# A change to a kernel

A Trainium2 kernel in raw Bass. Each change is traced through the code before it is run; then its result is given, and at the end why.

## The inputs

From the reference program:

~~~python
D_MODEL = 1024
BATCH = 1
SEQ = 512
DEPTH = 1
DEC_BATCH = 8
DEC_SEQ = 4
PAST_LEN = 4096
PAGE_SIZE = 128
MLSTM_WIDTH = D_MODEL // 2
MLSTM_HEADS = 4
MLSTM_DK = MLSTM_WIDTH // MLSTM_HEADS
MLSTM_DV = MLSTM_WIDTH // MLSTM_HEADS
CONV_WIDTH = D_MODEL - MLSTM_WIDTH
CONV_KERNEL = 31
CONV_GROUPS = 8
MIX_WIDTH = MLSTM_WIDTH + CONV_WIDTH
CHUNK = 64
IN_COLS = 4 * MLSTM_WIDTH + 2 * MLSTM_HEADS + 2 * CONV_WIDTH
PEER_HEADS = 8
N_KEYS = 128
N_EXPERTS = N_KEYS * N_KEYS
PEER_TOPK = 16
PEER_KEY_DIM = 256
PEER_HALF = PEER_KEY_DIM // 2
PEER_BLOCK = 256
EPS = 1e-6
kernel_name = 'hymba_mlstm_conformer_peer_step'
_drawn_inputs = setup_inputs
def setup_inputs(seed: int = 0) -> dict:
    key = jax.random.key(seed)
    ks = jax.random.split(key, 24)
    f32 = jnp.float32
    nrm = lambda k, s: jax.random.normal(k, s, dtype=f32)
    x_prompt = nrm(ks[0], (BATCH, SEQ, D_MODEL))
    x_sample = nrm(ks[1], (DEC_BATCH, DEC_SEQ, D_MODEL))
    state_C = 0.1 * nrm(ks[2], (DEPTH, DEC_BATCH, MLSTM_HEADS, MLSTM_DK, MLSTM_DV))
    state_n = 0.5 * nrm(ks[3], (DEPTH, DEC_BATCH, MLSTM_HEADS, MLSTM_DK))
    state_m = nrm(ks[4], (DEPTH, DEC_BATCH, MLSTM_HEADS))
    state_conv = 0.5 * nrm(ks[5], (DEPTH, DEC_BATCH, CONV_KERNEL - 1, CONV_WIDTH))
    norm_mix = 1.0 + 0.02 * nrm(ks[6], (DEPTH, D_MODEL))
    w_in = nrm(ks[7], (DEPTH, D_MODEL, IN_COLS)) * D_MODEL ** -0.5
    b_i = 0.1 * nrm(ks[8], (DEPTH, MLSTM_HEADS))
    b_f = 3.0 + 0.5 * nrm(ks[9], (DEPTH, MLSTM_HEADS))
    b_gates = jnp.concatenate([b_i, b_f], axis=-1)
    w_dw = nrm(ks[10], (DEPTH, CONV_KERNEL, CONV_WIDTH)) * CONV_KERNEL ** -0.5
    b_dw = 0.02 * nrm(ks[11], (DEPTH, CONV_WIDTH))
    gn_gain = 1.0 + 0.02 * nrm(ks[12], (DEPTH, CONV_WIDTH))
    gn_bias = 0.02 * nrm(ks[13], (DEPTH, CONV_WIDTH))
    w_out = nrm(ks[14], (DEPTH, MIX_WIDTH, D_MODEL)) * MIX_WIDTH ** -0.5
    norm_ffn = 1.0 + 0.02 * nrm(ks[15], (DEPTH, D_MODEL))
    w_query = nrm(ks[16], (DEPTH, D_MODEL, PEER_HEADS * PEER_KEY_DIM)) * D_MODEL ** -0.5
    keys1 = nrm(ks[17], (DEPTH, PEER_HEADS, N_KEYS, PEER_HALF)) * PEER_HALF ** -0.5
    keys2 = nrm(ks[18], (DEPTH, PEER_HEADS, N_KEYS, PEER_HALF)) * PEER_HALF ** -0.5
    u_experts = nrm(ks[19], (DEPTH, N_EXPERTS, D_MODEL)) * D_MODEL ** -0.5
    v_experts = 0.1 * nrm(ks[20], (DEPTH, N_EXPERTS, D_MODEL))
    norm_final = 1.0 + 0.02 * nrm(ks[21], (D_MODEL,))
    return {'x_prompt': x_prompt, 'x_sample': x_sample,
            'state_C': state_C, 'state_n': state_n, 'state_m': state_m, 'state_conv': state_conv,
            'norm_mix': norm_mix, 'w_in': w_in, 'b_gates': b_gates, 'w_dw': w_dw, 'b_dw': b_dw,
            'gn_gain': gn_gain, 'gn_bias': gn_bias, 'w_out': w_out, 'norm_ffn': norm_ffn,
            'w_query': w_query, 'keys1': keys1, 'keys2': keys2, 'u_experts': u_experts,
            'v_experts': v_experts, 'norm_final': norm_final}
def setup_inputs(seed=0):
    import zlib
    import numpy as np
    out = dict(_drawn_inputs(seed))
    spreads = {}
    factors = {'b_dw': 3.539, 'gn_gain': 5.921, 'gn_bias': 7.27, 'norm_ffn': 8.0, 'norm_final': 2.741}
    for name, (base, spread) in spreads.items():
        noise = np.random.default_rng([zlib.crc32(name.encode()), seed]).standard_normal(out[name].shape)
        drawn = base * np.exp(spread * noise) if base else spread * noise
        out[name] = __import__('jax').numpy.asarray(drawn.astype(out[name].dtype))
    for name, factor in factors.items():
        out[name] = (out[name] * factor).astype(out[name].dtype)
    return out
~~~

## The kernel

This version passes the check below. Parts that the changes do not touch are left out, as marked.

~~~python
import concourse.bass as bass
from concourse import mybir
from contextlib import ExitStack
D = 1024
KC = D // 128
SEQ, NB, NT = 512, 8, 4
NS = NB * NT
H = 4
CC = 4
TAPS = 31
HIST = TAPS - 1
QC = 16
PH = 8
TOPK = 16
PICKS = PH * TOPK
# ... lines 16 to 19 left out
CAND, FAR = 50, 42
PAIRS_NEAR = [(0, 1, 0, 8, 0)] + PAIRS[1:-1]
PAIRS_FAR = [(0, 1, 8, 8, 8)] + PAIRS[-1:]
ROWS = [NS, 128, 128, 128, 128]
GROUPS = [(1,), (2, 3, 4, 0)]
COL = [384, 0, 0, 128, 256]
WIDTH = [128, 384 + NS]
PROMPT_W = [128, 384]
MAX_W, MAX_P = 384 + NS, 384
# ... lines 29 to 33 left out
ORDER = [1, 2, 0, 3, 4]
EO = [ORDER.index(t) for t in range(5)]
SECOND_SUM = (2, 3)
Y_AT = {1: 2}
N_IN, N_OUT = 24, 8
N_W = N_IN + N_OUT + QC
EARLY = 4
# ... lines 41 to 47 left out
HEADS = [[*range(PH)], [*range(EARLY, PH), *range(EARLY)]]
# ... lines 49 to 57 left out
PART = 32
N_PICK = [PICKS * NS // 128] + [PICKS] * 4
FIRST = [sum(N_PICK[s] for s in ORDER[:EO[t]]) for t in range(5)]
TOTAL = sum(N_PICK)
N_PART = TOTAL // PART
# ... lines 63 to 68 left out
WIDER_AT = FIRST[2] + 3 * PART
JOIN_AT = [("v", 3), ("u", 18)] + [("u", WIDER_AT)] * 12
def plan_gathers():
    plan, u = [], 0
    for n in range(0, TOTAL, 4):
        while u < min(TOTAL, n + LEAD) and not (u in LATE_PICKS and n < u):
# ... lines 75 to 78 left out
LATE_PICKS = [FIRST[2]]
# ... lines 80 to 89 left out
        times, before = taken.get(slot, (0, None))
# ... lines 91 to 94 left out
PLACE = place_gathers()
N_SLOTS = RING + len(JOIN_AT)
def tile_of(n):
    return next(t for t in range(5) if FIRST[t] <= n < FIRST[t] + N_PICK[t])
def order_of_banks():
# ... lines 100 to 104 left out
    def outputs(g):
# ... lines 106 to 110 left out
        for head in HEADS[g]:
            jobs.extend((kind, g, c) for kind in ("query", "score") for c in (2 * head, 2 * head + 1))
    inputs(0)
    project(0, 0, 4)
    jobs += [("gates", 0), ("gffn",)]
    project(0, 4, 16)
    jobs += [("mean", "first", 0), ("cols", 1)]
    project(0, 16, 18)
    jobs.append(("kTr", 1))
    project(0, 18, 20)
    jobs.append(("var", "first", 0))
    project(0, 20, 22)
    jobs += [("dens", 1), ("mean", "first", 1)]
    project(0, 22, 24)
    jobs += [("var", "first", 1), ("hT", 1)]
    outputs(0)
    def early(head):
        jobs.extend((kind, 2, c) for kind in ("query", "score") for c in (2 * head, 2 * head + 1))
    inputs(1)
    jobs.append(("gates", 1))
    project(1, 0, 12)
    jobs.append(("conv", 1, 0))
    project(1, 12, 14)
    jobs.append(("conv", 1, 1))
    project(1, 14, 16)
    jobs.append(("cols", 2))
    project(1, 16, 18)
    jobs += [("conv", 1, 2), ("kTr", 2), ("state", 2)]
    project(1, 18, 20)
    jobs += [("mean", "rest", 0), ("conv", 1, 3), ("mean", "rest", 1)]
    project(1, 20, 21)
    jobs.append(("mean", "rest", 2))
    project(1, 21, 22)
    jobs += [("mean", "rest", 3), ("var", "rest", 0)]
    project(1, 22, 23)
    jobs.append(("var", "rest", 1))
    project(1, 23, 24)
    jobs += [("var", "rest", 2), ("dens", 2), ("var", "rest", 3), ("hT", 2)]
    jobs.extend(("early", j) for j in range(6))
    jobs.append(("mean", "sample", 0))
    jobs.extend(("early", j) for j in range(6, N_OUT))
    jobs += [("var", "sample", 0), ("x2T", 2, 0), ("x2T", 2, 1)]
    early(0)
    jobs.append(("cols", 3))
    early(1)
    jobs += [("kTr", 3), ("state", 3), ("dens", 3)]
    early(2)
    jobs += [("hT", 3), ("cols", 4)]
    early(3)
    jobs += [("kTr", 4), ("state", 4), ("dens", 4), ("hT", 4), ("cols", 0), ("kTr", 0), ("state", 0), ("dens", 0), ("hT", 0)]
    outputs(1)
    return {name: n for n, name in enumerate(jobs)}
BANKS = order_of_banks()
JOBS = list(BANKS)
ALL = slice(0, CC)
NORMS = {"first": (0, slice(0, 128), [(0, slice(0, 2)), (1, slice(2, 4))]),
         "rest": (1, slice(0, MAX_P), [(2, slice(0, 1)), (3, slice(1, 2)), (4, slice(2, 3)), (5, slice(3, 4))]),
         "sample": (1, slice(MAX_P, MAX_W), [(6, ALL)])}
DVE_STEPS = ("r8 d21 r5 d15 g1 d12 r1 d4 r1 d1 r1 d3 r1 d2 r1 d2 r1 d4 r1 d2 g1 d2 r1 d4 r2 d24 g1 d24 r1 d2 r1 d1 "
             "r1 d1 r1 d3 r1 d1 g1 r5 d34 g1 d19 r1 d3 r1 d1 r2 d1 r1 d6 r1 g1 d4 r2 d3 r1 d1 r1 d1 f1 d7 r1 d4 r2 "
             "d4 r2 d4 r1 d8 g1 r2 d4 r2 d4 r1 d8 r2 d4 r2 d4 r1 d4 r1 d2 g1 d2 r1 d4 r2 d4 r1 d8 r2 d4 r2 d8 g1 "
             "d4 r1 d4 r1 d4 r2 d4 r1 d4 f1 d12 g1 d4 r1 d4 r2 d4 r1 d4 r1 f1 d16 g1 d4 r1 d4 r1 d4 r2 d4 r1 d16 "
             "g1 d4 r1 d4 r2 d4 r1 d4 r1 d16 g1 d32 g1 d12 f1 d20 g1 d32 g1 d32 g1")
DVE_BY = [0, 0, 0, 0, 0, 0, 0, 0, 0, 0, 0, 0, 0, 0, 0, 0, 0, 0, 0, 0, 0, 0, 0, 0, 0, 0, 0, 0, 0, 0, 0, 0, 0, 0, 0, 0, 0,
    0, 0, 0, 0, 0, 0, 0, 0, 0, 0, 0, 0, 0, 0, 0, 0, 0, 0, 0, 0, 0, 0, 0, 0, 0, 0, 0, 0, 0, 0, 0, 0, 0, 0, 0, 0, 0,
    0, 0, 0, 8, 29, 54, 54, 55, 70, 90, 90, 101, 101, 101, 101, 107, 107, 112, 116, 119, 121, 125, 129, 129, 130,
    130, 130, 130, 131, 131, 134, 134, 134, 134, 134, 134, 137, 138, 139, 140, 142, 146, 146, 146, 146, 148, 148,
    154, 154, 156, 159, 159, 160, 160, 161, 161, 161, 163, 164, 164, 165, 165, 165, 166, 171, 171, 175, 175, 178,
    179, 182, 182, 186, 186, 190, 190, 194, 194, 198, 198, 201, 202, 653]
PE_BY = [0, 0, 0, 0, 0, 0, 0, 0, 0, 0, 0, 0, 0, 0, 0, 0, 0, 0, 0, 0, 0, 0, 0, 0, 0, 0, 0, 0, 0, 0, 0, 0, 0, 0, 0, 0, 0,
    0, 0, 0, 0, 0, 0, 0, 0, 0, 0, 0, 0, 0, 0, 0, 0, 0, 0, 0, 0, 0, 0, 0, 0, 0, 0, 0, 0, 0, 0, 0, 0, 0, 0, 0, 0, 0,
    0, 0, 0, 0, 0, 0, 0, 0, 0, 0, 0, 0, 0, 0, 0, 0, 0, 1, 1, 2, 2, 3, 4, 4, 5, 5, 6, 6, 7, 7, 8, 8, 8, 9, 10, 10,
    11, 11, 12, 12, 13, 13, 13, 14, 14, 14, 15, 15, 15, 15, 16, 17, 17, 17, 17, 18, 18, 18, 18, 18, 18, 18, 18, 19,
    19, 19, 19, 19, 19, 19, 19, 19, 20, 20, 20, 20, 20, 20, 20, 20, 21, 22, 23, 23, 24, 24, 24, 24, 25, 26, 26, 27,
    28, 30, 32, 32, 32, 32, 32, 32, 32, 32, 32, 32, 32, 32, 32, 32, 32, 32, 32, 32, 32, 32, 32, 32, 32, 32, 33, 33,
    33, 33, 34, 34, 34, 35, 35, 36, 36, 36, 36, 37, 37, 37, 37, 38, 38, 38, 38, 39, 39, 39, 39, 40, 40, 40, 40, 40,
    41, 41]
ACT_STEPS = ("g5 f1 g4 f1 g1 f1 g4 f1 g3")
ACT_BY = [0, 0, 0, 0, 0, 0, 0, 0, 0, 0, 0, 0, 0, 0, 0, 0, 0, 0, 0, 0, 0, 0, 0, 0, 0, 0, 0, 0, 0, 0, 0, 0, 0, 0, 0, 0, 0,
    0, 0, 0, 0, 0, 0, 0, 0, 0, 0, 0, 0, 0, 0, 0, 0, 0, 0, 0, 0, 0, 0, 0, 0, 0, 0, 0, 0, 0, 0, 0, 0, 0, 0, 0, 0, 0,
    0, 0, 0, 0, 0, 0, 0, 0, 0, 0, 0, 1, 1, 1, 1, 1, 1, 1, 1, 1, 1, 1, 1, 1, 2, 2, 2, 2, 2, 2, 2, 2, 2, 2, 2, 2, 2,
    2, 2, 3, 3, 3, 3, 3, 3, 3, 3, 3, 3, 3, 3, 3, 3, 3, 3, 3, 3, 3, 3, 3, 3, 3, 3, 3, 3, 3, 3, 3, 3, 3, 3, 3, 4, 4,
# ... lines 193 to 198 stand in the diff
    def __init__(self, engine, sem):
        self.engine, self.sem, self.n = engine, sem, 0
    def __call__(self, ins):
        self.n += 1
        ins.then_inc(self.sem, 1)
    def done(self, but=0):
        if self.n - but > 0:
            self.engine.wait_ge(self.sem, self.n - but)
def build(nc, a, o):
    f32, u32 = mybir.dt.float32, mybir.dt.uint32
    ALU, ACT, AX = mybir.AluOpType, mybir.ActivationFunctionType, mybir.AxisListType
    J = BANKS
    with ExitStack() as ctx:
        def sb(name, shape, dt=f32):
            return ctx.enter_context(nc.sbuf_tensor(name, shape, dt))
        def sem(name):
            return ctx.enter_context(nc.semaphore(name))
        def view(region_, at, **dims):
            n = 1
            for d in dims.values():
                n *= d
            flat = region_[:, at:at + n]
            if len(dims) == 1:
                return flat
            names = " ".join(dims)
            return flat.rearrange(f"p ({names}) -> p {names}", **dims)
        x_flat = sb("x_res", [128, 5 * D])
        x = view(x_flat, 0, t=5, n=D)
        w_ring = sb("w_ring", [128, W_SLOTS * D])
        actT_flat = sb("act_T", [128, KC * MAX_W])
        actT = view(actT_flat, 0, k=KC, n=MAX_W)
        v_flat = sb("v_rows", [128, 4 * H * 128])
        v = view(v_flat, 0, t=4, h=H, e=128)
        sigo_flat = sb("sig_o_T", [128, H * MAX_W])
        region = sb("region", [128, 4 * H * MAX_W])
        ct = [view(region, 0, c=CC, n=w) for w in WIDTH]
        cv = [view(region, H * w, c=CC, n=w) for w in WIDTH]
        qT = [view(region, 2 * H * w, h=H, n=w) for w in WIDTH]
        kT = [view(region, 3 * H * w, h=H, n=w) for w in WIDTH]
        sigo = [view(sigo_flat, 0, h=H, n=w) for w in WIDTH]
        qry = [view(sigo_flat, 0, s=2, n=w) for w in WIDTH]
        vm = [qT[1][0:NS, :, 128 * i:128 * i + 128] for i in range(3)]
        Cs_flat = sb("C_sample", [128, H * NB * 128])
        Cs = [view(Cs_flat, h * D, b=NB, e=128) for h in range(H)]
        up = view(Cs_flat, 0, c=CC, n=HIST + MAX_P)
        us = view(Cs_flat, CC * (HIST + MAX_P), c=CC, b=NB, w=HIST + NT)
        TAP_AT = CC * (HIST + MAX_P) + CC * NB * (HIST + NT)
        taps_4 = view(Cs_flat, TAP_AT, q=SHIFTS * TAP_GROUPS, n=32)
        w_4 = view(Cs_flat, TAP_AT + SHIFTS * TAP_GROUPS * 32, c=CC, i=4, g=TAP_GROUPS)
        shifted = view(region, 0, i=4, n=MAX_W)
        IN_CV = CC * MAX_W // 128
        scores_rest = sb("scores_rest", [128, (QC - CC * MAX_W // 128) * 128])
        xs = v_flat[:, D:2 * D]
        gains = [v_flat[:, D:2 * D], region[:, 2304:2304 + D], v_flat[:, 0:D]]
        qry_2 = view(region, 2048, s=2, n=128)
        gain_y = Cs_flat[:, 0:D]
        qm_flat = sb("q_by_sequence", [128, H * NB * NS + NS])
        qm = [view(qm_flat, h * NB * NS, n=NB * NS) for h in range(H)]
        keys_flat = sb("keys_T", [128, QC * 128])
        keys = view(keys_flat, 0, c=QC, k=128)
        ring = sb("ring", [128, RING * D])
        homes = [(ring, s * D) for s in range(RING)] + [(x_flat, D), (w_ring, 3 * D)] + \
                [(Cs_flat, s * D) for s in range(1, 4)] + [(w_ring, s * D) for s in range(3)] + [(actT_flat, s * D) for s in range(3)] + \
                [(keys_flat, 0), (keys_flat, D), (sigo_flat, 0)]
        slot = [t[:, at:at + D] for t, at in homes]
        w_homes = [(w_ring, s * D) for s in range(W_SLOTS)] + [(ring, s * D) for s in range(N_OUT)]
        w_slot = [view(t, at, k=KC, n=128) for t, at in w_homes]
        Cp = sb("C_prompt", [128, H, 128])
        rowsIF = sb("rows_if", [4, 2, MAX_W])
        scratch = sb("scratch", [128, 2432])
        att = view(scratch, 0, h=H, n=128)
        num = view(scratch, 512, h=H, e=128)
        kw = view(scratch, 1024, h=H, e=128)
        taps_s = view(scratch, 0, c=CC, b=NB, j=TAPS)
        R = view(scratch, 1536, k=7, n=128)[0:4]
        lf = scratch[0:4, 1536:1536 + MAX_W]
        gffn_rows = scratch[0:KC, 512:640]
        lists = sb("lists", [128, 520])
        topv = view(lists, 0, c=4, k=TOPK)
        topf = view(lists, 64, c=4, k=TOPK)
        both = view(lists, 0, q=4, s=2, k=TOPK)
        topi = view(lists, 128, c=4, k=TOPK)
        cands = view(lists, 192, q=4, c=CAND)
        cand, ceid = cands[:, 0:2], cands[:, 2:4]
        best = view(lists, 392, h=2, k=TOPK)
        pos = view(lists, 424, h=2, k=TOPK)
        posf = view(lists, 456, h=2, k=TOPK)
        eid = view(lists, 488, h=2, k=TOPK)
        hit_flat = sb("hit", [128, TOPK * CAND])
        hit = view(hit_flat, 0, k=TOPK, c=CAND)
        wg_in = view(hit_flat, 4 * CAND, k=KC, h=2 * H)
        hist_in = view(ring, N_OUT * D, q=CC * NB, w=HIST)
        hist_out = view(v_flat, 0, q=CC * NB, w=HIST)
        idx = sb("expert_idx", [128, 8 * PART], u32)
        idxT = sb("expert_idx_by_token", [128, 8 * PART], u32)
        sub = sb("score_minus_max", [128, 8, PART])
        dots = sb("dots", [128, 4, PART])
        z = sb("z", [128, PART])
        zsum = sb("z_sum", [128, 2 * N_PART])
        zcols = sb("z_columns", [128, 2, PART * 32])
        diag = sb("diag", [128, MAX_W])
        ident = sb("ident", [128, 128])
        blank = sb("perm_fold", [128, 128 + NS + 128])
        perm, fold, negP = (blank[:, at:at + n] for at, n in ((0, 128), (128, NS), (128 + NS, 128)))
        halves = sb("halves", [128, 128])
        negS = sb("neg_sample", [NS, NS])
        sel = sb("sel", [4, H, 128])
        bmask = sb("batch_mask", [NS, NB])
        ones = sb("ones", [128, 1])
        iota_i = hit[:, 0, :].bitcast(mybir.dt.int32)
        iota = sb("iota", [128, CAND])
        zero = sb("zero", [4, 1])
        keepS = sb("keep_sample", [4, NS])
        dropS = sb("drop_sample", [4, NS])
# ... lines 313 to 335 left out
        P = ctx.enter_context(nc.psum_tensor("pp", [128, D], f32))
        pp = [P[:, 0:512], P[:, 512:1024]]
        A = ctx.enter_context(nc.psum_tensor("a", [128, D], f32))
        A0, A1 = A[:, 0:512], A[:, 512:1024]
        Y = ctx.enter_context(nc.psum_tensor("y", [128, D], f32))
        xn_now = ctx.enter_context(nc.psum_tensor("x_normed", [128, D], f32))
        hit_late = view(P, 0, k=TOPK, c=CAND)
# ... lines 343 to 371 left out
        sumsq3, y_ready = sem("sumsq3"), sem("y_ready")
        out_s, out_c, out_p, out_y = sem("out_s"), sem("out_c"), sem("out_p"), sem("out_y")
        s_act, s_dve, s_pool = sem("s_act"), sem("s_dve"), sem("s_pool")
# ... lines 375 to 377 left out
        def evacuated(eng, job):
            eng.wait_ge(pp_free[J[job] % 2], J[job] // 2 + 1)
# ... lines 380 to 410 left out
        def sum_of(t):
            return A if t in SECOND_SUM else Y
        def y_of(t):
            return x[0:ROWS[t], Y_AT.get(t, t), :]
        def parts_before(t):
            return FIRST[t] // PART
# ... lines 417 to 420 left out
        def _(sp):
# ... lines 422 to 439 left out
            sp.dma_start(gains[0], a["norm_ffn"].broadcast_to([128, D])).then_inc(ld_gain, 16)
# ... lines 441 to 462 left out
            sp.dma_start(gains[1], a["norm_ffn"].broadcast_to([128, D])).then_inc(ld_gain, 16)
            load_w(EARLY_Q + 4, OUT_1 + 4)
            sp.wait_ge(att_done, 5)
            sp.dma_start(gains[2], a["norm_ffn"].broadcast_to([128, D])).then_inc(ld_gain, 16)
# ... lines 467 to 473 left out
            for s in range(1, 4):
                sp.dma_start(xs[NS * s:NS * (s + 1), :], xs[0:NS, :]).then_inc(spread_x, 16)
            load_w(Q_1 + 4, Q_1 + 8)
            sp.wait_ge(out_c, 16 * H)
            sp.dma_start(gain_y, a["norm_final"].broadcast_to([128, D])).then_inc(ld_gain_y, 16)
            load_w(Q_1 + 8, len(UNITS))
            for t in ORDER:
                sp.wait_ge(y_ready, EO[t] + 1)
                if t == 0:
                    sp.dma_start(o["y_s"], x[0:NS, 0, :]).then_inc(out_y, 16)
# ... lines 484 to 492 left out
        def _(pool):
# ... lines 494 to 498 left out
            step(pool.memset(ident[:, :], 0.0))
# ... lines 500 to 502 left out
            const(pool.affine_select(out=ident[:, :], in_=ident[:, :], compare_op=ALU.not_equal, fill=1.0,
                                     base=0, pattern=[[-1, 128]], channel_multiplier=1))
            assert n_const[0] == C_IDENT
            for t, value in ((blank, 0.0), (halves, 1.0 / 64), (negS, 0.0), (bmask, 1.0), (dropS, 0.0), (keepS, 1.0)):
# ... lines 507 to 513 left out
            step(pool.iota(iota_i[:, :], [[1, CAND]], base=0, channel_multiplier=0))
# ... lines 515 to 540 left out
            for s in range(4):
                ins = pool.affine_select(out=fold[:, :], in_=fold[:, :], compare_op=ALU.not_equal, fill=1.0,
                                         base=-NS * s, pattern=[[-1, NS]], channel_multiplier=1)
# ... lines 544 to 573 left out
            for kind, n in PLAN:
                s, times, before = PLACE[kind, n]
                t = tile_of(n)
                if kind == "u" and n % PART == 0:
                    parts += 1
                    pool.wait_ge(picked, parts + 2 if n else 1)
                if kind == "u" and n in (TOPK // 2, TOPK):
                    pool.wait_ge(picked, n // (TOPK // 2) + 1)
                if kind == "v" and n % PART == 0 and t:
                    parts_v += 1
                    pool.wait_ge(picked_v, parts_v)
                if (kind, n) == ("u", WIDER_AT):
                    filled(pool, ("score", 1, LAST_SCORE))
# ... lines 587 to 591 left out
                if before is None and s == W_SLOT:
                    filled(pool, ("query", 0, QC - 1))
# ... lines 594 to 597 left out
                at = n % (8 * PART)
# ... lines 599 to 606 left out
        def _(pe):
# ... lines 608 to 613 left out
            def keep():
                points[0] += 1
                experts(PE_BY[points[0]])
            def transposes(name, rows, block_of, count, us):
                p = job(name)
                for i in range(count):
                    ins = pe.transpose(p[:, i * 128:i * 128 + rows], block_of(i), ident[0:rows, 0:rows])
# ... lines 621 to 641 left out
            def inputs(g):
# ... lines 643 to 653 left out
                for t in GROUPS[g]:
                    for half in range(2):
                        evacuated(pe, ("xT", t, half))
# ... lines 657 to 673 left out
            def by_group(kind, unit, i):
# ... lines 675 to 685 left out
                else:
                    for c in range(chunks.start, chunks.stop):
                        evacuated(pe, ("conv", g, c))
# ... lines 689 to 705 left out
            def scores_in_chunk(t):
# ... lines 707 to 712 left out
                for kind, k in enumerate((1, 3, 4, 5)):
                    pe.transpose(p[0:rows, 4 * kind:4 * kind + 4], R[:, k, 0:rows], ident[0:4, 0:4])
# ... lines 715 to 719 left out
                for i in range(12, 16):
                    evacuated(pe, ("in", g, i))
# ... lines 722 to 726 left out
            def from_state(t):
                g = group_of(t)
                p = job(("state", t))
                if t == 0:
                    pe.wait_ge(ld_state, 16 * (H + 1))
                    for h in range(H):
                        for b in range(NB):
                            ins = pe.matmul(p[0:NS, h * 128:(h + 1) * 128], qm[h][:, b * NS:(b + 1) * NS], Cs[h][:, b, :],
# ... lines 735 to 740 left out
            def keys_by_rows(t):
                g = group_of(t)
                p = job(("kTr", t))
                for i in range(8, 12):
                    evacuated(pe, ("in", g, i))
                for h in range(H):
                    ins = pe.transpose(p[0:ROWS[t], h * 128:(h + 1) * 128], kT[g][:, h, cols_of(t)], ident[:, :])
                ins.then_inc(pp_full, 1)
                keep()
            def within_chunk(t):
# ... lines 751 to 753 left out
                for i in range(N_IN):
                    if KINDS[g][i][0] == "v":
                        evacuated(pe, ("in", g, i))
# ... lines 757 to 767 left out
                evacuated(pe, ("kTr", t))
# ... lines 769 to 783 left out
                pe.wait_ge(att_done, 1)
                p = [job(("out", 0, i)) for i in range(2)]
                for ks in (range(0, 4), range(4, 8)):
                    if ks[0]:
                        pe.wait_ge(mix_c, CC)
                    for i in range(2):
                        for j in range(4):
                            w = weights(N_IN + 4 * i + j)
                            for k in ks:
                                ins = pe.matmul(p[i][:, j * 128:(j + 1) * 128], actT[:, k, 0:128], w[:, k, :],
                                                start=(j == 0 and k == 0), stop=(k == KC - 1), skip_group_check=True)
                        if ks[0]:
                            ins.then_inc(pp_full, 1)
                        keep()
            def output(j):
                if j == 0:
                    pe.wait_ge(mix_c, 3 * CC)
                    pe.wait_ge(att_done, 5)
                by_rows(("out", 1, j), OUT_1 + j, GROUPS[1][1:])
            def output_early(j):
                if j == 0:
                    pe.wait_ge(mix_c, 2 * CC)
                    pe.wait_ge(att_done, 2)
                by_rows(("early", j), EARLY_OUT + j, (2,))
            def sample_state(unit):
                h, half = divmod(unit, 2)
                out = A1 if half else A0
                pe.wait_ge(vm_ready, unit + 1)
                if unit < 2:
                    pe.wait_ge(att_done, MO[0] + 1)
                else:
                    pe.wait_ge(cs_added, unit - 1)
                pe.matmul(out.rearrange("p (b e) -> p b e", b=NB // 2), kw[0:NS, h, :], vm[unit % 3],
                          start=True, stop=True).then_inc(cs_new, 1)
                keep()
            def turned(g, tiles):
                for j in (N_OUT - 2, N_OUT - 1):
                    if g:
                        evacuated(pe, ("early", j) if tiles == (2,) else ("out", 1, j))
                for t in tiles:
                    if t == 0:
                        pe.wait_ge(diag_ready, DIAG_ORDER.index("residual") + 1)
                    for half in range(2):
                        if g == 0:
                            evacuated(pe, ("out", 0, half))
                        blocks = [slice((4 * half + i) * 128, (4 * half + i + 1) * 128) for i in range(4)]
                        if t:
                            transposes(("x2T", t, half), 128, lambda i: x[:, t, blocks[i]], 4, 1.0)
                            continue
                        p = job(("x2T", 0, half))
                        for i in range(4):
                            ins = pe.matmul(p[:, i * 128:i * 128 + NS], x[0:NS, 0, blocks[i]], diag[0:NS, DIAG[0]:DIAG[0] + NS], start=True, stop=True)
                        ins.then_inc(pp_full, 1)
                        keep()
                for t in tiles:
                    for half in range(2):
                        evacuated(pe, ("x2T", t, half))
                if g == 0:
                    pe.wait_ge(ld_keys, 16)
            def query_head(g, head):
                lo = 128 if g and head < EARLY else 0
                tiles = GROUPS[g][1:] if lo else GROUPS[g]
                for c in (2 * head, 2 * head + 1):
                    at = N_IN + N_OUT + c if g == 0 else Q_1 + (c - 2 * EARLY) % QC
                    by_columns(("query", g, c), at, WIDTH[g], lo)
                for c in (2 * head, 2 * head + 1):
                    p = job(("score", g, c))
                    evacuated(pe, ("query", g, c))
                    for t in tiles:
                        rows = ROWS[t]
                        low = c // 4 * NS if t == 0 else 0
                        ins = pe.matmul(p[low:low + rows, COL[t]:COL[t] + 128], qry[g][:, c % 2, cols_of(t)],
                                        keys[:, c, :], start=True, stop=True)
                    ins.then_inc(pp_full, 1)
                    keep()
            def early_head(head):
                for c in (2 * head, 2 * head + 1):
                    by_columns(("query", 2, c), EARLY_Q + c, 128)
                for c in (2 * head, 2 * head + 1):
                    p = job(("score", 2, c))
# ... lines 864 to 870 stand in the diff
                    rows = ROWS[t]
                    total = sum_of(t)
                    if n == FIRST[t]:
                        before = [s for s in ORDER[:EO[t]] if (s in SECOND_SUM) == (t in SECOND_SUM)]
                        if before:
                            pe.wait_ge(y_ready, EO[before[-1]] + 1)
                        elif t in SECOND_SUM:
                            pe.wait_ge(cs_added, 2 * H)
                        for half in range(2):
                            pe.matmul(total[0:rows, half * 512:(half + 1) * 512], (perm if t else ident)[0:rows, 0:rows],
                                      x[0:rows, t, half * 512:(half + 1) * 512], start=True, stop=True, skip_group_check=True)
                    if at == 0:
                        pe.wait_ge(z_ready, part + 1)
                    for i in range(n, n + 4):
                        s, times, _ = PLACE["v", i]
                        pe.wait_ge(land[s], 16 * (times + 1))
                    for half in range(2):
                        for c in range(4):
                            rhs = slot[PLACE["v", n + c][0]][:, half * 512:(half + 1) * 512]
                            if t == 0:
                                lo, low = 32 * (at + c), 0
                            else:
                                lo, low = 32 * (at + c) + 7 - at // 4, 32 * c
# ... lines 894 to 899 stand in the diff
                pe.matmul(A1[:, 0:128], ident[:, :], ident[:, :], start=True, stop=True)
            inputs(0)
            project_in(0, 0, 4)
            gate_columns(0)
            pe.wait_ge(consts, N_CONST)
            p = job(("gffn",))
            pe.wait_ge(ld_gffn, 16)
            pe.transpose(p[:, 0:KC], gffn_rows, ident[0:KC, 0:KC]).then_inc(pp_full, 1)
            project_in(0, 4, 16)
            by_group("mean", "first", 0)
            scores_in_chunk(1)
            project_in(0, 16, 18)
            keys_by_rows(1)
            project_in(0, 18, 20)
            by_group("var", "first", 0)
            project_in(0, 20, 22)
            within_chunk(1)
            by_group("mean", "first", 1)
            project_in(0, 22, 24)
            by_group("var", "first", 1)
            heads_back(1)
            output_first()
            turned(0, (1,))
            for head in range(PH):
                query_head(0, head)
            inputs(1)
            project_in(1, 0, 12)
            conv(0)
            project_in(1, 12, 14)
            conv(1)
            project_in(1, 14, 16)
            scores_in_chunk(2)
            project_in(1, 16, 18)
            conv(2)
            keys_by_rows(2)
            from_state(2)
            project_in(1, 18, 20)
            by_group("mean", "rest", 0)
            conv(3)
            by_group("mean", "rest", 1)
            project_in(1, 20, 21)
            by_group("mean", "rest", 2)
            project_in(1, 21, 22)
            by_group("mean", "rest", 3)
            by_group("var", "rest", 0)
            project_in(1, 22, 23)
            by_group("var", "rest", 1)
            project_in(1, 23, 24)
            by_group("var", "rest", 2)
            within_chunk(2)
            by_group("var", "rest", 3)
            heads_back(2)
            for j in range(6):
                output_early(j)
            by_group("mean", "sample", 0)
            for j in range(6, N_OUT):
                output_early(j)
            by_group("var", "sample", 0)
            turned(1, (2,))
            early_head(0)
            scores_in_chunk(3)
            early_head(1)
            keys_by_rows(3)
            from_state(3)
            within_chunk(3)
            early_head(2)
            heads_back(3)
            scores_in_chunk(4)
            early_head(3)
            keys_by_rows(4)
            from_state(4)
            within_chunk(4)
            heads_back(4)
            scores_in_chunk(0)
            keys_by_rows(0)
            from_state(0)
            within_chunk(0)
            heads_back(0)
            for j in range(N_OUT):
                output(j)
                sample_state(j)
# ... lines 981 to 987 stand in the diff
            done, routed, gated_parts, finals, points, taken = [0], [0], [0], [0], [-1], [0]
            STEPS = spelled(DVE_STEPS)
            def bc(ap, axis, shape):
                return ap.unsqueeze(axis).broadcast_to(shape)
            def keep():
                points[0] += 1
                stream(DVE_BY[points[0]])
            def stream(upto):
                while taken[0] < upto:
                    kind = STEPS[taken[0]]
                    taken[0] += 1
                    one(kind)
            def one(kind):
                if kind == "d":
                    dot_product(done[0])
                elif kind == "r":
                    next(routes)
                elif kind == "g":
                    gates(gated_parts[0])
                    gated_parts[0] += 1
                else:
                    final(ORDER[finals[0]])
                    finals[0] += 1
            def gates(p):
                t = tile_of(PART * p)
                dve.wait_ge(z_act, p + 1)
                step(dve.reciprocal(zsum[:, 2 * p:2 * p + 2], zsum[:, 2 * p:2 * p + 2]))
                step.done()
                for h in range(2):
                    k = slice(TOPK * h, TOPK * (h + 1))
                    step(dve.scalar_tensor_tensor(out=z[:, k], in0=sub[:, p % 8, k], scalar=zsum[:, 2 * p + h:2 * p + h + 1],
                                                  in1=dots[:, p % 4, k], op0=ALU.mult, op1=ALU.mult))
                step.done()
                if p >= 2:
                    dve.wait_ge(v_done, PART * (p - 1))
                spots = zcols[:, p % 2, :].rearrange("p (i w) -> p i w", w=32)
                if t == 0:
                    shape = [128, PART, NS]
                    dve.tensor_tensor(spots, bc(z[:, :], 2, shape), bc(fold[:, :], 1, shape), ALU.mult).then_inc(z_ready, 1)
                    return
                if p >= 2 and tile_of(PART * (p - 2)) == 0:
                    step(dve.memset(zcols[:, p % 2, :], 0.0))
                    step.done()
                for j in range(4):
                    rows = slice(32 * j, 32 * j + 32)
                    ins = dve.transpose(spots[rows, :, 7 + 8 * j], z[rows, :])
                    if j < 3:
                        step(ins)
                ins.then_inc(z_ready, 1)
            def final(t):
                rows = ROWS[t]
                dve.wait_ge(sumsq3, EO[t] + 1)
                if EO[t] == 0:
                    dve.wait_ge(ld_gain_y, 16)
                step(dve.reciprocal(rstd[0:rows, 2, t:t + 1], ss[0:rows, 2, t:t + 1]))
                step.done()
                dve.scalar_tensor_tensor(out=y_of(t), in0=sum_of(t)[0:rows, :], scalar=rstd[0:rows, 2, t:t + 1],
                                         in1=gain_y[0:rows, :], op0=ALU.mult, op1=ALU.mult).then_inc(y_ready, 1)
            def dot_product(n):
                t = tile_of(n)
                if n == FIRST[t]:
                    if n:
                        dve.wait_ge(u_free, n)
                    if t:
                        which = (None, 0, 1, 2, 2)[t]
                        dve.wait_ge(rstd2, which + 1)
                        dve.wait_ge(ld_gain, 16 * (which + 1))
                        dve.scalar_tensor_tensor(out=xn_now[:, :], in0=x[:, t, :], scalar=rstd[:, 1, t:t + 1], in1=gains[which],
                                                 op0=ALU.mult, op1=ALU.mult).then_inc(xn_ready, 1)
                    else:
                        dve.wait_ge(spread_x, 48)
                        dve.tensor_copy(xn_now[:, :], xs).then_inc(xn_ready, 1)
                    dve.wait_ge(xn_ready, EO[t] + 1)
                s, times, _ = PLACE["u", n]
                part, at = divmod(n, PART)
                dve.wait_ge(land[s], 16 * (times + 1))
                dve.scalar_tensor_tensor(out=slot[s], in0=slot[s], scalar=1.0, in1=xn_now[:, :],
                                         op0=ALU.mult, op1=ALU.mult,
                                         accum_out=dots[:, part % 4, at:at + 1]).then_inc(u_free, 1)
                done[0] = n + 1
# ... lines 1068 to 1088 left out
            def root1(t):
# ... lines 1090 to 1096 left out
                dve.tensor_scalar(diag[0:rows, DIAG[t]:DIAG[t] + rows], ident[0:rows, 0:rows], rstd[0:rows, 0, t:t + 1], None,
                                  ALU.mult).then_inc(diag_ready, 1)
            def gate_rows(g):
                n = WIDTH[g]
                evacuated(dve, ("gates", g))
# ... lines 1102 to 1111 left out
            def gated(g, run):
                n = PROMPT_W[g]
                last = 2 * run.stop - 1
                evacuated(dve, ("in", g, last))
                evacuated(dve, ("in", g, last - 1))
# ... lines 1117 to 1141 left out
            def conv_sample(t):
# ... lines 1143 to 1150 left out
                if t == NT - 1:
                    step.done()
                    all_ = cv[1][:, :, MAX_P:MAX_W]
                    dve.tensor_tensor(all_, all_, bc(bdw[:, :], 2, [128, CC, NS]), ALU.add).then_inc(conv_s_done, 1)
                keep()
            def centre(unit, only=None):
                g, cols_, steps = NORMS[unit]
                n = cols_.stop - cols_.start
                for i, (_, chunks) in enumerate(steps):
# ... lines 1160 to 1169 left out
            def scale(unit, only=None):
                g, cols_, steps = NORMS[unit]
                for i, (_, chunks) in enumerate(steps):
                    if only not in (None, i):
                        continue
                    evacuated(dve, ("var", unit, i))
# ... lines 1176 to 1254 left out
            def normalise(t):
# ... lines 1256 to 1289 left out
                if t != 1:
                    evacuated(dve, ("state", t))
# ... lines 1292 to 1300 left out
            def new_state(t):
# ... lines 1302 to 1314 left out
                if t == 1:
                    for i in range(22, 24):
                        evacuated(dve, ("in", 0, i))
# ... lines 1318 to 1330 left out
            def residual(g, j):
# ... lines 1332 to 1338 left out
                else:
                    step(dve.tensor_tensor(x[:, 3:5, span], x[:, 3:5, span], p[:, 0:256].rearrange("p (t e) -> p t e", t=2), ALU.add))
                    ins = dve.tensor_tensor(x[0:NS, 0, span], x[0:NS, 0, span], p[0:NS, 256:384], ALU.add)
# ... lines 1342 to 1349 left out
            def top_lists(t, part, heads):
# ... lines 1351 to 1356 left out
                evacuated(dve, ("score", g, last))
                evacuated(dve, ("score", g, last - 1))
# ... lines 1359 to 1388 left out
            def candidates(t, part, heads):
# ... lines 1390 to 1414 left out
                step(dve.tensor_tensor(below, best[:, hs, :], best[:, hs, 0:1].broadcast_to([128, n, TOPK]), ALU.subtract))
                step.done()
                yield
            def experts_of(t, part, heads):
                shape = [128, TOPK, CAND]
                found = hit
                if parts_before(t) + part >= LATE_PARTS:
                    evacuated(dve, ("score", 1, LAST_SCORE))
# ... lines 1423 to 1433 left out
                at = PART * (p % 8)
                now = slice(at + TOPK * heads[0], at + TOPK * (heads[-1] + 1))
                dve.tensor_copy(idx[:, now], eid[:, heads[0]:heads[-1] + 1, :].rearrange("p h k -> p (h k)")).then_inc(picked, 1)
                dve.wait_ge(picked, p + 3)
                now = slice(at, at + PART)
                if t:
                    dve.transpose(idxT[:, now], idx[:, now]).then_inc(picked_v, 1)
            def first_eight():
# ... lines 1442 to 1445 left out
                step(dve.memset(cands[:, 0, TOPK // 2:TOPK], LOW))
                step(dve.memset(cands[:, 2, TOPK // 2:TOPK], 0.0))
# ... lines 1448 to 1480 left out
                evacuated(dve, ("score", 0, 1))
                evacuated(dve, ("score", 0, 0))
# ... lines 1483 to 1499 left out
                best_of(far, CAND)
                experts_at(far, CAND)
# ... lines 1502 to 1512 left out
            def all_parts():
                for p in range(N_PART):
                    t = tile_of(PART * p)
# ... lines 1516 to 1518 left out
            sum_of_squares(0, 1, actT_flat[:, 0:D])
# ... lines 1520 to 1531 left out
            evacuated(dve, ("gffn",))
# ... lines 1533 to 1539 left out
            for j in range(2):
                evacuated(dve, ("out", 0, j))
# ... lines 1542 to 1615 left out
            step(dve.reciprocal(rstd[0:NS, 1, 0:1], ss[0:NS, 1, 0:1]))
            step.done()
            dve.tensor_scalar(diag[0:NS, DIAG[0]:DIAG[0] + NS], ident[0:NS, 0:NS], rstd[0:NS, 1, 0:1], None, ALU.mult).then_inc(diag_ready, 1)
# ... lines 1619 to 1622 left out
            dve.scalar_tensor_tensor(out=xs[0:NS, :], in0=x[0:NS, 0, :], scalar=rstd[0:NS, 1, 0:1],
                                     in1=gains[2][0:NS, :], op0=ALU.mult, op1=ALU.mult).then_inc(xs_ready, 1)
# ... lines 1625 to 1628 left out
        def _(act):
# ... lines 1630 to 1636 left out
            def stream(upto):
                while taken[0] < upto:
# ... lines 1639 to 1647 left out
            def norm1(t):
                rows = ROWS[t]
                A(ss[0:rows, 0, t:t + 1], ss[0:rows, 0, t:t + 1], ACT.Sqrt, bias=eps[0:rows, :], scale=1.0 / D).then_inc(sumsq1, 1)
# ... lines 1651 to 1690 left out
            def input_chunk(g, i):
# ... lines 1692 to 1713 left out
                elif g:
# ... lines 1715 to 1717 left out
                    step(A(v[0:NS, V_ROW[0], c, :], p[0:NS, MAX_P:MAX_P + 128], ACT.Copy))
# ... lines 1719 to 1774 left out
            def deviations(unit, only=None):
                g, cols_, steps = NORMS[unit]
                n = cols_.stop - cols_.start
                for i, (_, chunks) in enumerate(steps):
# ... lines 1779 to 1795 left out
            def masked(unit):
                h, half = divmod(unit, 2)
                if unit == 0:
                    act.wait_ge(att_done, 5)
                    evacuated(act, ("in", 1, 22))
                    evacuated(act, ("in", 1, 23))
                if unit >= 3:
                    act.wait_ge(cs_new, unit - 2)
                for b in range(4):
                    at = 4 * half + b
                    ins = A(vm[unit % 3][:, b, :], v[0:NS, V_ROW[0], h, :], ACT.Copy, scale=bmask[:, at:at + 1])
# ... lines 1807 to 1820 left out
            def sums_sqrt(lo, hi, rows):
                step.done()
                A(ss[0:rows, 1, lo:hi], ss[0:rows, 1, lo:hi], ACT.Sqrt, bias=eps[0:rows, :], scale=1.0 / D).then_inc(sumsq2, 1)
# ... lines 1824 to 1828 left out
            def query_head(g, head):
# ... lines 1830 to 1837 left out
                if head == HEADS[g][0]:
# ... lines 1839 to 1841 left out
                for c in (2 * head, 2 * head + 1):
                    job = ("score", g, c)
                    filled(act, job)
                    for t in tiles:
                        if t == 0:
                            part = slice(c // 4 * NS, (c // 4 + 1) * NS)
# ... lines 1848 to 1854 left out
            def early_head(head):
# ... lines 1856 to 1862 left out
                for c in (2 * head, 2 * head + 1):
                    job = ("score", 2, c)
# ... lines 1865 to 1867 left out
            def gates(upto):
                for p in range(parts[0], upto):
                    parts[0] = p + 1
                    act.wait_ge(u_free, PART * p + 24)
                    for h in range(2):
                        s = sub[:, p % 8, TOPK * h:TOPK * (h + 1)]
                        step(A(s, s, ACT.Exp, accum_out=zsum[:, 2 * p + h:2 * p + h + 1]))
                    act.wait_ge(u_free, PART * (p + 1))
                    step.done()
                    A(dots[:, p % 4, :], dots[:, p % 4, :], ACT.Gelu).then_inc(z_act, 1)
            def final(t):
                rows = ROWS[t]
                act.wait_ge(v_done, FIRST[t] + N_PICK[t] + (4 if t in Y_AT else 0))
# ... lines 1881 to 1884 left out
                A(ss[0:rows, 2, t:t + 1], ss[0:rows, 2, t:t + 1], ACT.Sqrt, bias=eps[0:rows, :], scale=1.0 / D).then_inc(sumsq3, 1)
# ... lines 1886 to 1894 left out
            A(diag[:, DIAG[1]:DIAG[1] + 128], ident[:, :], ACT.Copy, scale=rstd[:, 0, 1:2]).then_inc(diag_ready, 1)
# ... lines 1896 to 1962 left out
            for j in (N_OUT - 2, N_OUT - 1):
                evacuated(act, ("early", j))
            deviations("sample")
            act.wait_ge(conv_s_done, 1)
            square2(2, scratch[:, 0:D])
# ... lines 1968 to 1993 left out
            for j in (N_OUT - 2, N_OUT - 1):
                evacuated(act, ("out", 1, j))
            act.wait_ge(cs_new, 2 * H)
            for i, t in enumerate((0, 3, 4)):
                square2(t, region[:, 3328 + i * D:3328 + (i + 1) * D])
                if t == 0:
                    sums_sqrt(0, 1, NS)
# ... lines 2001 to 2007 left out
            for head in HEADS[1]:
# ... lines 2009 to 2013 left out
def kernel(x_prompt, x_sample, state_C, state_n, state_m, state_conv, norm_mix, w_in, b_gates, w_dw, b_dw,
# ... lines 2015 to 2028 left out
    ins = {
        "x_sample": x_sample.reshape(NS, D), "x_prompt": x_prompt[0],
# ... lines 2031 to 2038 left out
        "keys_T": np.stack([keys1[0], keys2[0]], axis=1).reshape(QC, 128, 128).transpose(2, 0, 1),
        "norm_ffn": norm_ffn[0:1], "norm_final": norm_final.reshape(1, D),
        "u_experts": u_experts[0], "v_experts": v_experts[0],
    }
    outs = {"y_p": (SEQ, D), "y_s": (NS, D), "C_p": (128, H, 128), "n_p": (128, H), "m_p": (H, 1),
# ... lines 2044 to 2054 left out
    return (r["y_p"].reshape(1, SEQ, D), r["y_s"].reshape(NB, NT, D),
# ... lines 2056 to 2063 left out
~~~

## The check

Each version is built for the chip and then run in the instruction-level simulator with its race detector on. The run must end, and the outputs must be finite and agree with the reference within bounds. A version can fail by a data race, a semaphore race, a deadlock, NaN or inf, wrong values, a read of memory that it has not written, or a refusal by the build. The simulator fills memory that was never written with NaN and refuses most reads of bytes that still belong to an earlier tile. The race detector takes semaphore waits and drains, with what follows from them, as order. Queue order serves between TensorE's matmuls and transposes, except in the row-tile case below; on another engine it does not order a compute instruction's write after an earlier compute instruction's read, whatever the distance. It also counts as data races, when nothing orders them, two engines on one PSUM bank and 32-partition quadrant, reads included; two matmuls from different row tiles of one tiling mode into one bank and quadrant; and two Pool instructions in which different Q7 cores both read or both write the same 16 partitions, the cores being counted from each operand's start partition. A wait on an engine's compute instruction covers its earlier compute instructions. Most reads of SBUF or PSUM bytes last written under another tensor's name are refused, padding included.

## Change 1, to the kernel above

~~~diff
--- before.py
+++ after.py
@@ -193,6 +193,7 @@
     4, 4, 4, 4, 4, 4, 4, 4, 4, 4, 4, 4, 4, 4, 4, 4, 5, 5, 5, 5, 5, 5, 5, 5, 5, 5, 5, 5, 6, 6, 6, 6, 6, 6, 6, 6, 6,
     6, 6, 6, 6, 6, 6, 7, 7, 7, 7, 7, 7, 7, 7, 7, 7, 7, 7, 7, 7, 7, 7, 7]
 LATE_PARTS = 8
+BETWEEN = 12
 def spelled(words):
     return [word[0] for word in words.split() for _ in range(int(word[1:]))]
 class Steps:
@@ -864,7 +865,7 @@
                     evacuated(pe, ("query", 2, c))
                     pe.matmul(p[:, 0:128], qry_2[:, c % 2, :], keys[:, c, :], start=True, stop=True).then_inc(pp_full, 1)
                     keep()
-            def experts(upto):
+            def experts(upto, apart=False):
                 for n in range(4 * done[0], 4 * upto, 4):
                     t = tile_of(n)
                     part, at = divmod(n, PART)
@@ -894,6 +895,9 @@
                             ins = pe.matmul(total[low:low + 32, half * 512:(half + 1) * 512], zcols[:, part % 2, lo:lo + 32], rhs,
                                             start=False, stop=True, skip_group_check=True)
                     ins.then_inc(v_done, 4)
+                    if apart:
+                        for _ in range(BETWEEN):
+                            pe.matmul(P[:, TOPK * CAND:D], ident[:, :], blank[:, 0:D - TOPK * CAND], start=True, stop=True)
                 done[0] = max(done[0], upto)
             pe.wait_ge(consts, C_IDENT)
             for i in range(14):
@@ -981,7 +985,9 @@
             turned(1, (3, 4, 0))
             for head in HEADS[1]:
                 query_head(1, head)
-            experts(TOTAL // 4)
+            for c in (QC - 2, QC - 1):
+                evacuated(pe, ("score", 1, HEADS[1][-1] * 2 + c - QC + 2))
+            experts(TOTAL // 4, True)
         @block.vector
         def _(dve):
             step = Steps(dve, s_dve)
~~~

### Trace

1. The diff, hunk by hunk.
- Hunk 1 adds `BETWEEN = 12`.
- Hunk 2 gives `experts` a flag `apart=False`.
- Hunk 3, under `apart`, adds 12 matmuls after each `ins.then_inc(v_done, 4)`. They write `P[:, TOPK * CAND:D]`, read `ident[:, :]` and `blank[:, 0:D - TOPK * CAND]`, and carry no increment.
- Hunk 4 adds two TensorE `evacuated` waits on `pp_free` and passes `True` to the last `experts` call.

2. Shapes. `TOPK * CAND` = 16·50 = 800, so the output is `P[:, 800:1024]`: 224 fp32 columns, bytes 3200 to 4095. That lies inside the second bank of `P`, which is `pp[1] = P[:, 512:1024]`, on all four quadrants. `blank` has 128+32+128 = 288 columns, so 0:224 is in range. K=128, M=128 and N=224 ≤ 512, fp32 SBUF inputs and a PSUM output are legal for TensorE.

3. Are the inputs written and ordered? `blank` is set in the loop `((blank, 0.0), ...)` and refined by the `affine_select` on `fold`. Columns 0:224 cover `perm`, `fold` and half of `negP`, all under the tensor name `perm_fold`. TensorE passes `pe.wait_ge(consts, C_IDENT)` and `pe.wait_ge(consts, N_CONST)` early. The counting of `consts` is partly left out. No printed line writes `blank` later, so this gives no finding.

4. The new waits. `HEADS[1]` = [4,5,6,7,0,1,2,3], so its last entry is 3. For c=14 the index is 6+14−16+2 = 6, and for c=15 it is 7. The jobs `("score",1,6)` and `("score",1,7)` are the last two that `outputs(1)` appends. ScalarE takes them through `filled(act, job)`, which needs only `pp_full`, and TensorE has issued those increments before the new waits. VectorE already waits on `evacuated(dve, ("score", 1, LAST_SCORE))`. No cycle shows. These waits order the first filler after ScalarE's last reads of both `pp` banks.

5. Does the `start=True` disturb a sum? The Trainium skill, PSUM page, says a first matmul clears the written-bits of its own 2 KiB bank only. The expert sums go to `A` or `Y` through `sum_of(t)`, which are separate tensors in other banks. No group is open in `pp[1]` any more, so the sums stay intact.

6. Row tiles. The neighbours on TensorE are the expert matmuls, with 128-partition `zcols` and outputs in `A` or `Y`. The fillers use the full array into `P`. Queue order serves between them.

7. Who else uses that bank at this stage? `hit_late = view(P, 0, k=TOPK, c=CAND)` covers columns 0:800 of `P`. Rows k of 50 columns: k=10 spans 500:550, and k=11 to 15 span 550:800. Columns 512:800 therefore share the bank with the filler output 800:1024. The Trainium skill, PSUM page, states that two engines on one bank and quadrant collide even at disjoint columns, and the check counts this as a data race.

8. When does VectorE touch it? In `experts_of`, `found = hit`, then `if parts_before(t) + part >= LATE_PARTS: evacuated(dve, ("score", 1, LAST_SCORE))`. The line that uses `hit_late` is left out. The printed lines show VectorE waiting, for parts 8 and up, until the last score job has left `pp`, and `hit_late` is a view of that memory with `shape = [128, TOPK, CAND]`.

9. Counting parts and groups. `N_PICK` = [32,128,128,128,128], so `TOTAL` = 544, `N_PART` = 17 and there are 136 groups of four. With `ORDER` [1,2,0,3,4], `FIRST` is 0, 128, 256, 288, 416 for t = 1, 2, 0, 3, 4. The last `PE_BY` entry is 41, so the tail call starts no later than group 41: n=164, part 5, at=4. It ends at n=540, part 16. Parts 8 to 16 are routed late, and they too begin only after the last score is evacuated.

10. Is the first filler ordered against the late routing? The group at n=164 needs `land[s]` for its v slots, with `z_ready` 6 taken at n=160. None of these follows the routing of the later parts, since picks of part 5 precede them. In the other direction, VectorE waits for TensorE through `v_done`: `dve.wait_ge(v_done, PART * (p - 1))`. That increment sits before each group's fillers, so it covers only the fillers of earlier groups.

11. A middle trip. The `v_done` wait in `gates(p)` covers TensorE only up to pick 32(p−1). TensorE then runs the eight groups of part p with 96 fillers, while `DVE_STEPS` continues with `r` steps until the tail `r1 d16 g1 d32 g1 d12 f1 d20 g1 d32 g1 d32 g1`. Routing steps between `g1` at p and `g1` at p+1 have no wait on those fillers. The fillers wait on `z_ready` p+1, on gathers of part p, which was picked earlier, and at a tile's first pick on `y_ready`. Neither side orders the other. Only the last four or five parts run after routing ends.

12. Weighing. Shapes, inputs, written-bits and the new waits close. The fillers in `P[:, 800:1024]` and VectorE's late use of columns 512:800 through `hit_late` share one bank and all quadrants with no semaphore between them, over several parts. The forecast is a PSUM bank conflict, reported as a data race.

Verdict before the run: it fails with a data race (chance of passing: 6 in 100).

### Result

The version failed with a data race.

~~~text
PsumBankConflict: PSUM bank conflict (core 0): DVE WRITE(pp) and the earlier PE WRITE(pp) both use PSUM bank 1, partitions 0-31, and nothing orders them: the earlier instruction is PE instruction #2099 and engine DVE is only synchronized with PE instructions through #2067.
Prior Instruction I-7724 :  PE Matmult out=[dt.float32@pp_set+800:[[1024, 128], [1, 224]]] in=[dt.float32@perm_fold_set:[[288, 128], [1, 224]], dt.float32@ident_set:[[128, 128], [1, 128]]] start_tensor_calc=True stop_tensor_calc=True tile_size=(128, 128) tile_position=(0, 0) 
Current Instruction I-11855 : DVE TensorTensor wait:S[pp_free0]>=106 out=[dt.float32@pp_set:[[1024, 128], [1, 800]]] in=[dt.float32@iota_set:[[50, 128], [0, 16], [1, 50]], dt.float32@lists_set+456:[[520, 128], [1, 16], [0, 50]]] op=AluOpType.is_equal  update:S[s_dve]++1
~~~

## Trying a fix

Steps 7 and 11 found this: the filler at `pp_set+800` (PE #2099) shares bank 1 with the `hit_late` write, DVE being synchronized only through #2067. Fillers must wait out routing; the last five `gates` follow the last `r`, so `z_ready` 13, awaited at part 12, supplies that order.

~~~diff
--- before.py
+++ after.py
@@ -195,4 +195,5 @@
 LATE_PARTS = 8
 BETWEEN = 12
+ROUTED = N_PART - DVE_STEPS[DVE_STEPS.rindex("r"):].count("g")
 def spelled(words):
     return [word[0] for word in words.split() for _ in range(int(word[1:]))]
@@ -896,5 +897,5 @@
                                             start=False, stop=True, skip_group_check=True)
                     ins.then_inc(v_done, 4)
-                    if apart:
+                    if apart and part >= ROUTED:
                         for _ in range(BETWEEN):
                             pe.matmul(P[:, TOPK * CAND:D], ident[:, :], blank[:, 0:D - TOPK * CAND], start=True, stop=True)
~~~

`ROUTED` is 17 - 5 = 12. TensorE takes `z_ready` 13 before the first filler, and `gates(12)` stands behind every routing step on VectorE, so all uses of `hit_late` are ordered first. ScalarE's reads are covered by the two new waits. The remaining risk is a left-out late user of `P`, such as the output of ScalarE's `final`, which likely goes to `y_of(t)`. The sums in `A` and `Y` stay apart, so a pass is expected. Chance of passing: 88 in 100.

The patched version passed the check.

The run confirms that no conflict remains with fillers from part 12 on; it does not show where `final` writes, which the forecast guessed from left-out lines, nor a chip's behaviour. The patch cures the fault and gives up the fillers of at least 55 groups, 41 to 95. "Fillers must wait out routing" is too strong: by the printed lines, whichever of `A` and `Y` the tile does not sum into could take them, behind a `y_ready` wait.

## Why change 1 failed

By the check and the Trainium skill, "PSUM — Partial Sum Buffer", two engines on one bank and quadrant collide even at disjoint columns. Before the change, VectorE's wait for the last score job was enough, as no printed TensorE line writes `P` after it. By that page a chip would raise `PSUM_COLLISION` and mostly drop VectorE's write whenever the two overlap in time (not run).

The trace in hindsight. Steps 7, 10 and 11 decided it and hold. Step 8 rested on a left-out line, the use of `hit_late`; the message bears it out, showing VectorE writing 800 columns of `pp` behind a `pp_free0` wait. Step 3 rested on the left-out counting of `consts`, and step 4 on ScalarE evacuation lines that are partly left out. Step 9 took the start of the tail call from the last `PE_BY` entry; the message does not name the group or part. Step 11's remark on the last parts is what the patched version rests on. The trace named no second fault, and the run showed none.

To carry over. When matmuls are added into seemingly spare PSUM columns, list every view of that tensor that reaches the same 2 KiB bank in the same 32-partition quadrants and check that a semaphore wait, or what follows from one, orders each other engine's use against the new writes; disjoint columns do not separate them.
